# A change to a kernel

A Trainium2 kernel in raw Bass for eight cores. Each change is traced through the code before it is run; then its result is given, and at the end why.

## The inputs

From the reference program:

~~~python
D_MODEL = 1024
BATCH = 16
SEQ = 2048
DEPTH = 1
DEC_BATCH = 16
DEC_SEQ = 64
PAST_LEN = 4096
CHUNK = 64
N_MEM = 256
H_A = 8
DH_A = 64
BAND_CHUNKS = 8
WIN_A = BAND_CHUNKS * CHUNK
REL_CLIP = 128
H_B = 4
DH_B = 64
H_M = 4
DH_M = 128
D_A = H_A * DH_A
D_B = H_B * 2 * DH_B
D_M = H_M * DH_M
N_BRANCH = 3
D_IN = 3 * D_A + 3 * D_B + D_M + N_BRANCH * D_MODEL
D_FF = 2816
CONV_W = 3
Q_BLOCK = 128
EPS = 1e-6
NEG_INF = -1e30
def setup_inputs(seed: int = 0) -> dict:
    key = jax.random.key(seed)
    ks = iter(jax.random.split(key, 40))
    def nrm(shape, scale=1.0):
        return jax.random.normal(next(ks), shape, jnp.float32) * scale
    a_buf = min(WIN_A, PAST_LEN)
    return {
        "x_prompt": nrm((BATCH, SEQ, D_MODEL)),
        "x_sample": nrm((DEC_BATCH, DEC_SEQ, D_MODEL)),
        "mem_prompt": nrm((BATCH, N_MEM, D_MODEL)),
        "cache_a_k": nrm((DEPTH, DEC_BATCH, a_buf, H_A, DH_A)),
        "cache_a_v": nrm((DEPTH, DEC_BATCH, a_buf, H_A, DH_A)),
        "cache_b_k": nrm((DEPTH, DEC_BATCH, PAST_LEN, H_B, 2 * DH_B)),
        "cache_b_v": nrm((DEPTH, DEC_BATCH, PAST_LEN, H_B, 2 * DH_B)),
        "cache_mem_k": nrm((DEPTH, DEC_BATCH, N_MEM, H_M, DH_M)),
        "cache_mem_v": nrm((DEPTH, DEC_BATCH, N_MEM, H_M, DH_M)),
        "state_ffn_conv": nrm((DEPTH, DEC_BATCH, CONV_W - 1, D_FF)),
        "g_mix": 1.0 + nrm((DEPTH, D_MODEL), 0.02),
        "w_in": nrm((DEPTH, D_MODEL, D_IN), D_MODEL ** -0.5),
        "b_gate": nrm((DEPTH, N_BRANCH * D_MODEL), 0.02),
        "rel_bias": nrm((DEPTH, H_A, 2 * REL_CLIP + 1), 0.1),
        "lam_q": nrm((DEPTH, 2, DH_B), 0.1),
        "lam_k": nrm((DEPTH, 2, DH_B), 0.1),
        "g_sub": 1.0 + nrm((DEPTH, 2 * DH_B), 0.02),
        "g_mem": 1.0 + nrm((DEPTH, D_MODEL), 0.02),
        "w_mem_kv": nrm((DEPTH, D_MODEL, 2 * D_M), D_MODEL ** -0.5),
        "w_oa": nrm((DEPTH, D_A, D_MODEL), D_A ** -0.5),
        "w_ob": nrm((DEPTH, D_B, D_MODEL), D_B ** -0.5),
        "w_om": nrm((DEPTH, D_M, D_MODEL), D_M ** -0.5),
        "w_out": nrm((DEPTH, D_MODEL, D_MODEL), D_MODEL ** -0.5),
        "g_ffn": 1.0 + nrm((DEPTH, D_MODEL), 0.02),
        "w_up": nrm((DEPTH, D_MODEL, 2 * D_FF), D_MODEL ** -0.5),
        "w_conv": nrm((DEPTH, CONV_W, D_FF), CONV_W ** -0.5),
        "b_conv": nrm((DEPTH, D_FF), 0.02),
        "w_down": nrm((DEPTH, D_FF, D_MODEL), D_FF ** -0.5),
        "g_final": 1.0 + nrm((D_MODEL,), 0.02),
    }
~~~

## The kernel

This version passes the check below. Parts that the changes do not touch are left out, as marked.

~~~python
import numpy as np
from contextlib import ExitStack
import concourse.bass as bass
import concourse.mybir as mybir
from concourse.bass_utils import run_bass_kernel_spmd
F32 = mybir.dt.float32
BF16 = mybir.dt.bfloat16
AF = mybir.ActivationFunctionType
ALU = mybir.AluOpType
AX = mybir.AxisListType
D = 1024
KD = 8
SEQ = 2048
TS = 512
NSTEP = SEQ // TS
DFF = 2816
NFF = 22
LPAST = 4096
# ... lines 19 to 25 stand in the diff
        self.handle = handle
        self.count = 0
class Values:
# ... lines 29 to 39 left out
    def up(self, name, *events):
        s = self.sema(name)
        s.count += 1
        for ev in events:
            self.events[ev] = (name, s.count)
        return s.handle, 1
    def up_dma(self, name, *events):
        s = self.sema(name)
        s.count += 16
        for ev in events:
            self.events[ev] = (name, s.count)
        return s.handle, 16
# ... lines 52 to 55 left out
    def number(self, kind, key):
        of = self.numbers.setdefault(kind, {})
        of[key] = len(of)
        return of[key]
# ... lines 60 to 68 left out
    def wait_ge(self, *event):
        if self.values.known is None:
            return
        name, value = self.values.known.events[event]
        if self.passed.get(name, 0) < value:
            self.passed[name] = value
            self.e.wait_ge(self.values.sema(name).handle, value)
def build_nc():
    known = None
    for _ in range(2):
# ... lines 79 to 84 left out
def program(nc, es, v):
    pe, act, dve, pool, sp = [Engine(e, v) for e in (nc.tensor, nc.scalar, nc.vector, nc.gpsimd, nc.sync)]
    def din(name, shape):
        return nc.dram_tensor(name, list(shape), F32, kind="ExternalInput").ap()
    def dout(name, shape):
        return nc.dram_tensor(name, list(shape), F32, kind="ExternalOutput").ap()
    def sb(name, shape, dt):
        return es.enter_context(nc.sbuf_tensor("s_" + name, list(shape), dt))
    xp = din("xp", [2, SEQ, D]); xs = din("xs", [2, 64, D]); memp = din("memp", [2, 256, D])
# ... lines 94 to 100 left out
    g4 = din("g4", [4, 128, D])
# ... lines 102 to 119 left out
    biasB0 = sb("biasB0", [128, 2, 16], F32)
    rbfar = sb("rbfar", [128, 8], F32); nrb = sb("nrb", [128, 8], F32)
    bg = sb("bg", [128, 24], F32); wc = sb("wc", [128, NFF, 3], F32); bc = sb("bc", [128, NFF], F32)
    gsubs = sb("gsubs", [128, 1], F32); gsubr = sb("gsubr", [128, 128], F32); nlam = sb("nlam", [128, 1], F32); lams = sb("lams", [128, 2], F32)
# ... lines 124 to 130 stand in the diff
    omT = sb("omT", [128, 4, TS], BF16)
    oaT, obT = U[:, 12:16, :], U[:, 16:20, :]
    ring = sb("ring", [128, NRING, RING_COLS], BF16)
    pT = sb("pT", [128, 4, 2, 512], BF16)
    onorm = sb("onorm", [128, 2, 4, 128], BF16)
    zr = sb("zr", [128, 2, 8], F32); zl = sb("zl", [128, 2, 4], F32); ssb = sb("ssb", [128, 2, 4], F32)
    wk = sb("wk", [128, 6, 512], F32)
    abuf = sb("abuf", [128, 3, 514], F32)
    ahist = sb("ahist", [128, 2, NFF, 2], F32)
    stg = sb("stg", [128, 3, 512], F32)
    xn = sb("xn", [128, 2, D], BF16)
    stat = sb("stat", [128, 64], F32)
# ... lines 143 to 145 left out
    psall = es.enter_context(nc.psum_tensor("ps", [128, 8, 512], F32))
    ps = [psall[:, i, :] for i in range(8)]
    psT = ps[7].bitcast(BF16)
    qaT = lambda c: U[:, c, :]
    qbT = lambda h: U[:, 4 + h, :]
    qmT = lambda h: U[:, 8 + h, :]
    SAMPLE = 8
    prompt = lambda n: n < SAMPLE
# ... lines 154 to 182 stand in the diff
            return [(0, KD, 512, w_cols(w_in, i * 512, 512), 128, 512)]
        if kind == "mg":
            parts = [(512 * j, 4, 128, w_cols(w, i * 128, 128), 128, 128) for j, w in enumerate((w_oa, w_ob, w_om))]
            return parts + [(1536 + bb * 128, KD, 128, w_cols(w_in, 3584 + bb * 1024 + i * 128, 128), 128, 384) for bb in range(3)]
        if kind == "out":
            return [(0, KD, 512, w_cols(w_out, i * 512, 512), 128, 512)]
# ... lines 189 to 197 stand in the diff
        g = v.number("gemm", key)
        if g >= 7:
            pe.wait_ge("free", g - 7)
        return ps[g % 7]
# ... lines 202 to 205 left out
    def bank(key):
        return ps[v.of("gemm", key) % 7]
    def freed(key):
        return ("free", v.of("gemm", key))
# ... lines 210 to 212 left out
        kind, n, i = key[0], key[1], key[2]
# ... lines 214 to 219 left out
        return staged(key) and key[0] in ("tva", "tvb", "tmv")
    def t_norm(kind, n, i, tsz):
        u = norm_no[(kind, n, i)]
        w = v.number("bank7", ("norm", u))
        pe.wait_ge("xn", u)
        if w:
            pe.wait_ge("bank7", w - 1)
        for k in range(KD):
# ... lines 228 to 233 stand in the diff
        if kind in ("mix", "mem"):
            act.wait_ge("xin", kind, n, i)
# ... lines 236 to 245 stand in the diff
        act.wait_ge("lnq", u)
        act.e.activation(out=r, in_=r, func=AF.Exp, scale=-0.5).then_inc(*v.up("a_stat", ("rstd", u)))
    def a_hT(kind, n, i, c0, tsz):
        u = norm_no[(kind, n, i)]
        if by_act(i):
# ... lines 251 to 271 stand in the diff
        if by_act(key[2]):
            act.wait_ge("full", key)
            if s >= 3:
                act.wait_ge("stored", s - 3)
                if v.has("vcopy", s - 3):
                    act.wait_ge("vcopy", s - 3)
            act.e.activation(out=stg[0:tsz, s % 3, 0:ncol], in_=bk[0:tsz, 0:ncol], func=AF.Copy
                             ).then_inc(*v.up("a_stg", ("stg", s), ("ev", key), freed(key)))
        act.wait_ge("stg", s)
        act.e.dma_start(out=dst, in_=stg[0:tsz, s % 3, 0:ncol]).then_inc(*v.up_dma("stored%d" % (s % 3), ("stored", s)))
    def d_stage(key, bk, tsz, ncol):
        s = v.of("stg", key)
        if not by_act(key[2]):
            dve.wait_ge("full", key)
            if s >= 3:
                dve.wait_ge("stored", s - 3)
                if v.has("vcopy", s - 3):
                    dve.wait_ge("vcopy", s - 3)
            dve.e.tensor_copy(out=stg[0:tsz, s % 3, 0:ncol], in_=bk[0:tsz, 0:ncol]
                              ).then_inc(*v.up("d_stg", ("stg", s), ("ev", key), freed(key)))
    def p_copy(key, dst, tsz):
        s = v.of("stg", key)
        pool.wait_ge("stg", s)
        pool.e.tensor_copy(out=dst, in_=stg[0:tsz, s % 3, :].rearrange("p (h d) -> p h d", h=dst.shape[1])).then_inc(*v.up("p_vcopy", ("vcopy", s), ("vrow", key)))
    def t_fm(key, wv, c0, K, rhs, ncols, kpart=128):
        bk = begin(key)
        for k in range(K):
            m = pe.e.matmul(bk[:, 0:ncols], lhsT=wv[0:kpart, k, c0:c0 + 128], rhs=rhs(k), start=(k == 0), stop=(k == K - 1))
        m.then_inc(*v.up("pe_gemm", ("full", key)))
    def t_tm(key, lhs, tsz, wv, ncol, K, waits=None):
        bk = begin(key)
        for k in range(K):
            if waits is not None:
                pe.wait_ge(*waits(k))
            m = pe.e.matmul(bk[0:tsz, 0:ncol], lhsT=lhs(k), rhs=wv[:, k, 0:ncol], start=(k == 0), stop=(k == K - 1))
        m.then_inc(*v.up("pe_gemm", ("full", key)))
    def t_slot(n, key):
# ... lines 309 to 381 stand in the diff
        if kind == "kb":
            return kbT[:, c, (n % 4) * TS:(n % 4 + 1) * TS] if prompt(n) else kbT[:, c, 0:128]
        return U[:, {"qa": 0, "qb": 4, "qm": 8}[kind] + c, 0:ntok(n)]
# ... lines 385 to 388 left out
        if kind in ("tka", "tva"):
# ... lines 390 to 393 left out
        for kind, g in PROJ:
# ... lines 395 to 398 left out
    def t_proj(n):
        t_wait_hT("mix", n)
        for kind, g, fm, tm in proj_parts(n):
            t_slot(n, ("in", g))
            wv = wview(n, ("in", g), 0, KD, 512)
# ... lines 404 to 414 left out
        for kind, g, fm, tm in proj_parts(n):
# ... lines 416 to 430 left out
        for kind, g, fm, tm in proj_parts(n):
# ... lines 432 to 447 left out
        for kind in ("va", "vb"):
# ... lines 449 to 489 left out
    def t_qk(n, its, i):
        kind, h, kt, j, q0, q1, u, first, last = its[i]
        s = 2 * (i % 2)
        if i >= 2:
            pe.wait_ge("exp", n, i - 2)
# ... lines 495 to 501 stand in the diff
            for x in range(2):
                r = slice(64 * x, 64 * x + 64)
                kT = kaT[r, h, (kt % 8) * 128:(kt % 8) * 128 + 128] if kind == "A" else kbT[r, h, kt * 128:(kt + 1) * 128]
                m = pe.e.matmul(ps[s + x][:, q0:q1], lhsT=kT, rhs=U[r, h + (0 if kind == "A" else 4), q0:q1], start=True, stop=True)
        m.then_inc(*v.up("pe_qk", ("qk", n, i)))
    def t_pv(n, its, i, opened):
        kind, h, kt, j, q0, q1, u, first, last = its[i]
        w = v.number("pT", (n, i))
        if first:
            for b in range(O_BANKS[kind]):
                g = v.number("obank", (n, u, b))
                if g >= 3:
                    pe.wait_ge("ofree", g - 3)
        pe.wait_ge("p", n, i)
# ... lines 516 to 522 stand in the diff
                                start=fresh, stop=last, skip_group_check=True)
        m.then_inc(*v.up("pe_pv", ("pv", n, i), ("pfree", w), *([("o", n, u)] if last else [])))
# ... lines 525 to 531 left out
    def t_attn(n):
        its = items(n)
        all_free()
        for kind in ("ka", "kb"):
            for c in range(4):
                pe.wait_ge("ev", (kind, n, c))
        for kind in ("tva", "tvb"):
# ... lines 539 to 553 left out
    def a_exp(n, its, i):
        kind, h, kt, j, q0, q1, u, first, last = its[i]
# ... lines 556 to 569 left out
        c0, bias = (max(q0, 256), biasB0[:, 1, o:o + 1]) if h == 0 else (q0, biasB[:, h, o:o + 1])
# ... lines 571 to 584 left out
    def d_mask(n, its, i):
        kind, h, kt, j, q0, q1, u, first, last = its[i]
# ... lines 587 to 598 left out
        kind, h = UNITS[u]
# ... lines 600 to 664 left out
    def p_attn(n):
        its = items(n)
        for i, (kind, h, kt, j, q0, q1, u, first, last) in enumerate(its):
            if kind == "A" and j < 3:
                cc = 64 * (2 * j + 1)
# ... lines 670 to 686 left out
    def t_qk_m(its, i, tag, qc):
        kind, h, m, mt, q0, q1, u, first, last = its[i]
# ... lines 689 to 692 left out
    def t_pv_m(its, i, tag):
        kind, h, m, mt, q0, q1, u, first, last = its[i]
# ... lines 695 to 759 left out
        bb, kind, j = x
# ... lines 761 to 769 left out
    def a_kT(x):
        if by_act(k_no[x]):
            k_ready(act, x)
            dst, src = k_dst(x)
            act.e.activation(out=dst, in_=src, func=AF.Copy
                             ).then_inc(*v.up("a_kT", ("kT", k_no[x]), ("bank7", v.of("bank7", ("k", x)))))
    def d_kT(x):
        if not by_act(k_no[x]):
            k_ready(dve, x)
            dst, src = k_dst(x)
            dve.e.tensor_copy(out=dst, in_=src).then_inc(*v.up("d_kT", ("kT", k_no[x]), ("bank7", v.of("bank7", ("k", x)))))
    def p_kin(x):
        bb, kind, j = x
        q = k_no[x]
        src = {"A": cak, "B": cbk, "M": cmk}[kind][bb, j * 128:(j + 1) * 128, :]
# ... lines 785 to 795 left out
        src = {"A": cav, "B": cbv}[kind][bb, j * 128:(j + 1) * 128, :]
# ... lines 797 to 799 left out
    def t_sA(bb):
# ... lines 801 to 812 left out
        for j in range(5):
            last, nk = j == 4, 64 if j == 4 else 128
# ... lines 815 to 836 left out
            for h in range(8):
                vv = va[0:64, bb, h, 0:64] if last else vtile[:, v_no[x] % 2, h * 64:(h + 1) * 64]
# ... lines 839 to 841 left out
            pe.e.matmul(ps[1][:, 0:512], lhsT=ones[0:nk, :], rhs=pS(w)[0:nk, 0:512], start=(j == 0), stop=last,
                        skip_group_check=True
# ... lines 844 to 883 left out
    def t_sB(bb):
        qc = bb * 64
        def qk(kt):
            last, nk = kt == 32, 64 if kt == 32 else 128
# ... lines 888 to 904 left out
        def pv(kt):
            last, nk = kt == 32, 64 if kt == 32 else 128
# ... lines 907 to 913 left out
            for h in range(4):
                for m in range(2):
                    g = m * 4 + h
                    vv = vb[0:64, bb, h, 0:128] if last else vtile[:, v_no[x] % 2, h * 128:(h + 1) * 128]
                    pe.e.matmul(ps[0][:, g * 64:(g + 1) * 64], lhsT=vv, rhs=pS(w)[0:nk, g * 64:(g + 1) * 64],
                                start=(kt == 0 and g == 0), stop=last, skip_group_check=True)
            pe.e.matmul(ps[1][:, 0:512], lhsT=ones[0:nk, :], rhs=pS(w)[0:nk, 0:512], start=(kt == 0), stop=last,
                        skip_group_check=True
                        ).then_inc(*v.up("pe_pv", ("pfree", w), ("soz", "B", bb, kt), *([] if last else [("vuse", v_no[x])])))
        qk(0)
        for kt in range(33):
# ... lines 925 to 931 left out
        for kt in range(33):
# ... lines 933 to 954 left out
        for kt in range(33):
# ... lines 956 to 1005 left out
    def t_merge(n):
# ... lines 1007 to 1009 left out
        for f in range(8):
# ... lines 1011 to 1015 left out
            elif f == 0:
                for bb in range(2):
                    pe.wait_ge("dout", ("sb", bb), 3)
# ... lines 1019 to 1025 left out
        so = [wview(n, ("out", cg), 0, KD, 512) for cg in range(2)]
        for cg in range(2):
            t_slot(n, ("out", cg))
# ... lines 1029 to 1034 stand in the diff
        c = ntok(n)
        for f in range(8):
            for bb in range(3):
                key = ("gt", n, f, bb)
                act.wait_ge("full", key)
# ... lines 1040 to 1045 left out
                act.e.activation(out=wk[:, (f % 2) * 3 + bb, 0:c], in_=bank(key)[:, 0:c], func=AF.Sigmoid,
                                 bias=bg[:, bb * 8 + f:bb * 8 + f + 1]).then_inc(*v.up("a_gate", ("gate", n, f, bb), freed(key)))
    def d_merge(n):
        c = ntok(n)
        for f in range(8):
            for bb, kind in enumerate(("oa", "ob", "om")):
# ... lines 1052 to 1054 left out
                dve.wait_ge("full", key)
                dve.e.tensor_tensor(out=g, in0=bank(key)[:, 0:c], in1=g, op=ALU.mult).then_inc(*v.up("d_gate", ("gmul", n, f, bb), freed(key)))
        for i, (c0, tsz) in enumerate(tiles(n)):
# ... lines 1058 to 1066 stand in the diff
        for f in range(8):
            g = [wk[:, (f % 2) * 3 + bb, 0:c] for bb in range(3)]
            pool.wait_ge("gmul", n, f, 1)
            pool.e.tensor_tensor(out=g[0], in0=g[0], in1=g[1], op=ALU.add).then_inc(*v.up("p_m", ("m01", n, f)))
            pool.wait_ge("gmul", n, f, 2)
            pool.wait_ge("m01", n, f)
# ... lines 1073 to 1090 stand in the diff
                v.number("stg", key)
                bk = begin(key)
                pe.wait_ge("hist", n, NFF - 1, hb)
# ... lines 1094 to 1110 stand in the diff
            if c >= 3:
                act.wait_ge("conv", n, c - 3)
                act.wait_ge("hist", n, c - 3, segs(n)[-1][2])
            elif n:
                act.wait_ge("conv", n - 1, NFF - 3 + (c - (NFF % 3)) % 3)
                act.wait_ge("hist", n - 1, NFF - 1, segs(n - 1)[-1][2])
            for q0, m, hb in segs(n):
                a0 = q0 + 2 * hb + 2
                x = act.e.activation(out=abuf[:, s, a0:a0 + m], in_=bank(key)[:, q0:q0 + m], func=AF.Copy)
            x.then_inc(*v.up("a_up", ("a", n, c), freed(key)))
            act.wait_ge("conv", n, c)
            r = wk[:, 3 + c % 3, 0:ntok(n)]
            act.e.activation(out=r, in_=r, func=AF.Gelu_apprx_tanh).then_inc(*v.up("a_gelu", ("gelu", n, c)))
        if last_t(n) or not prompt(n):
            for _, _, hb in segs(n):
                key = ("cs", n, hb)
                s = v.of("stg", key)
                act.wait_ge("full", key)
                act.wait_ge("stored", s - 3)
                if v.has("vcopy", s - 3):
                    act.wait_ge("vcopy", s - 3)
                act.e.activation(out=stg[0:NFF, s % 3, 0:256], in_=bank(key)[0:NFF, 0:256], func=AF.Copy
                                 ).then_inc(*v.up("a_stg", ("stg", s), freed(key)))
                act.wait_ge("stg", s)
# ... lines 1135 to 1143 stand in the diff
            dve.wait_ge("head", n, c)
            if c < 3:
                dve.wait_ge("m", n, 7)
            for q0, m, hb in segs(n):
                a0 = q0 + 2 * hb
                r = wk[:, 3 + c % 3, q0:q0 + m]
                dve.e.tensor_scalar(out=r, in0=abuf[:, s, a0 + 2:a0 + 2 + m], scalar1=wc[:, c, 2:3], scalar2=bc[:, c:c + 1],
                                    op0=ALU.mult, op1=ALU.add).then_inc(*v.up("d_conv", ("conv0", n, c, hb)))
                dve.wait_ge("conv0", n, c, hb)
                dve.e.scalar_tensor_tensor(out=r, in0=abuf[:, s, a0 + 1:a0 + 1 + m], scalar=wc[:, c, 1:2], in1=r,
                                           op0=ALU.mult, op1=ALU.add).then_inc(*v.up("d_conv", ("conv1", n, c, hb)))
                dve.wait_ge("conv1", n, c, hb)
                dve.e.scalar_tensor_tensor(out=r, in0=abuf[:, s, a0:a0 + m], scalar=wc[:, c, 0:1], in1=r,
                                           op0=ALU.mult, op1=ALU.add).then_inc(*v.up("d_conv", ("conv", n, c)))
            key = ("ug", n, c)
            dve.wait_ge("gelu", n, c)
# ... lines 1160 to 1174 stand in the diff
                pool.wait_ge("conv", n, c - 3)
            elif n:
                pool.wait_ge("conv", n - 1, NFF - 3 + (c - (NFF % 3)) % 3)
# ... lines 1178 to 1188 left out
    def a_fin(n):
        for i, (c0, tsz) in enumerate(tiles(n)):
            a_stats("fin", n, i, tsz)
            act.wait_ge("yfin", n, i)
            dst = y_p[n // 4, (n % 4) * TS + c0:(n % 4) * TS + c0 + tsz, :] if prompt(n) else y_s[i, :, :]
            act.e.dma_start(out=dst, in_=xt[0:tsz, i, :]).then_inc(*v.up_dma("stored_y%d" % i, ("stored_y", n, i)))
    def d_fin(n):
# ... lines 1196 to 1209 stand in the diff
            p_cast.done += 1
            if idx >= 4:
                pool.wait_ge("cast", idx - 4)
            for c0, K, ncol, src, np_, cs in slot_parts(slot_keys[idx]):
                dst = wscr[idx, 0:np_, c0:c0 + K * cs].rearrange("p (k c) -> p k c", k=K)[:, :, 0:ncol]
                pool.e.dma_start(out=dst, in_=src).then_inc(*v.up_dma("cast%d" % (idx % 4), ("cast", idx)))
    p_cast.done = 0
    def s_setup():
        for name, dst, src in (("identf", identf, ident_d[:, :]), ("rbfar", rbfar, rbfar_d[:, :]), ("bg", bg, bgT[:, :]),
# ... lines 1219 to 1223 left out
            sp.e.dma_start(out=out, in_=src).then_inc(*v.up_dma("const", ("const",), ("gain", "mem", 0)))
        for h in range(8):
            if h >= 4:
                sp.wait_ge("strip", h - 4)
            sp.e.dma_start(out=wk[:, 2 + h % 4, :], in_=relT_d[:, h, 0:512]).then_inc(*v.up_dma("rel%d" % (h % 4), ("rel", h)))
            sp.e.dma_start(out=abuf[:, 0, (h % 4) * 128:(h % 4) * 128 + 128], in_=relT_d[:, h, 512:640]
                           ).then_inc(*v.up_dma("rel%d" % (h % 4), ("rel", h)))
        sp.e.dma_start(out=gb[:, 0, :], in_=g4[0, :, :]).then_inc(*v.up_dma("gain0", ("gain", "mix", 0)))
        sp.e.dma_start(out=gb[:, 1, :], in_=g4[2, :, :]).then_inc(*v.up_dma("gain1", ("gain", "ffn", 0)))
# ... lines 1233 to 1239 left out
    def d_setup():
# ... lines 1241 to 1267 left out
        dve.e.tensor_scalar(out=nlam[:], in0=nlam[:], scalar1=-LAM_INIT, scalar2=None, op0=ALU.add).then_inc(*v.up("d_set", ("setup_d",)))
# ... lines 1269 to 1282 left out
    def tensor_program():
        pe.wait_ge("ident")
        pe.wait_ge("const")
# ... lines 1286 to 1295 stand in the diff
            else:
                for bb in range(2):
                    t_sA(bb)
                    t_sB(bb)
                    t_sM(bb)
            t_merge(n)
            t_ffn(n)
# ... lines 1303 to 1313 stand in the diff
            else:
                for bb in range(2):
                    a_sA(bb)
                    a_sB(bb)
                    a_sM(bb)
            a_merge(n)
            a_ffn(n)
            a_fin(n)
# ... lines 1322 to 1331 stand in the diff
            else:
                for bb in range(2):
                    d_sA(bb)
# ... lines 1335 to 1339 left out
    def gpsimd_program():
        p_setup()
        for n in range(9):
            if prompt(n) and n % 4 == 0:
                if n:
# ... lines 1345 to 1351 stand in the diff
            else:
                p_sample()
            p_merge(n)
            p_ffn(n)
            p_fin(n)
    def sync_program():
        s_setup()
        for w, (n, key) in enumerate(loads):
            if w >= NRING:
                sp.wait_ge("slot", w - NRING)
# ... lines 1362 to 1367 stand in the diff
                    sp.e.dma_start(out=sa_v[i, 0:448, :], in_=cav[i, 64:512, :]).then_inc(*v.up_dma("stored_c", ("stored_c",)))
            if (n, key) == (8, ("in", 1)):
                sp.wait_ge("full", ("cs", 7, 0))
                sp.e.dma_start(out=ahist[:, :, :, :], in_=sconvT[:, :, :, :]).then_inc(*v.up_dma("hist_in", ("hist_in",)))
        for s in range(3):
            sp.wait_ge("stored", max(x for x in range(v.count("stg")) if x % 3 == s))
        for i in range(4):
            sp.wait_ge("stored_y", 8 if i < 2 else 7, i)
        sp.wait_ge("stored_c")
# ... lines 1377 to 1382 left out
def kernel(x_prompt, x_sample, mem_prompt, cache_a_k, cache_a_v, cache_b_k, cache_b_v,
# ... lines 1384 to 1390 left out
    g4 = f(np.stack([np.tile(np.asarray(g).reshape(1, D), (128, 1)) for g in (g_mix[0], g_mem[0], g_ffn[0], g_final)]))
# ... lines 1392 to 1415 left out
        m.update(xp=f(x_prompt[sl]), xs=f(x_sample[sl]), memp=f(mem_prompt[sl]),
                 cak=f(np.asarray(cache_a_k[0, sl]).reshape(2, 512, 512)), cav=f(np.asarray(cache_a_v[0, sl]).reshape(2, 512, 512)),
                 cbk=f(np.asarray(cache_b_k[0, sl]).reshape(2, LPAST, 512)), cbv=f(np.asarray(cache_b_v[0, sl]).reshape(2, LPAST, 512)),
                 cmk=f(np.asarray(cache_mem_k[0, sl]).reshape(2, 256, 512)), cmv=f(np.asarray(cache_mem_v[0, sl]).reshape(2, 256, 512)),
                 sconvT=f(np.asarray(state_ffn_conv[0, sl]).reshape(2, 2, NFF, 128).transpose(3, 0, 2, 1)))
# ... lines 1421 to 1434 left out
~~~

## The check

Each version is built for the chip and then run in the instruction-level simulator with its race detector on. The run must end, and the outputs must be finite and agree with the reference within bounds. A version can fail by a data race, a semaphore race, a deadlock, NaN or inf, wrong values, a read of memory that it has not written, or a refusal by the build. The simulator fills memory that was never written with NaN and refuses most reads of bytes that still belong to an earlier tile. The race detector takes semaphore waits and drains, with what follows from them, as order. Queue order serves between TensorE's matmuls and transposes, except in the row-tile case below; on another engine it does not order a compute instruction's write after an earlier compute instruction's read, whatever the distance. It also counts as data races, when nothing orders them, two engines on one PSUM bank and 32-partition quadrant, reads included; two matmuls from different row tiles of one tiling mode into one bank and quadrant; and two Pool instructions in which different Q7 cores both read or both write the same 16 partitions, the cores being counted from each operand's start partition. A wait on an engine's compute instruction covers its earlier compute instructions. Most reads of SBUF or PSUM bytes last written under another tensor's name are refused, padding included.

## Change 1, to the kernel above

~~~diff
--- before.py
+++ after.py
@@ -19,7 +19,7 @@
 EPS = 1e-6
 LAM_INIT = 0.2
 NRING = 3
-RING_COLS = 5632
+RING_COLS = 4608
 SLOPES = [2.0 ** (-8.0 * (h + 1) / 4.0) for h in range(4)]
 class Signal:
     def __init__(self, handle):
@@ -124,7 +124,7 @@
     gb = sb("gb", [128, 3, D], F32)
     kbT = sb("kbT", [128, 4, SEQ], BF16); vb = sb("vb", [128, 16, 4, 130], BF16)
     kaT = sb("kaT", [128, 4, 1024], BF16); va = sb("va", [128, 8, 8, 66], BF16)
-    mkT = sb("mkT", [128, 4, 256], BF16); mv = sb("mv", [128, 2, 4, 130], BF16)
+    mkT = sb("mkT", [128, 4, 512], BF16); mv = sb("mv", [128, 4, 4, 130], BF16)
     xt = sb("xt", [128, 4, D], F32)
     hT = sb("hT", [128, KD, TS], BF16)
     U = sb("U", [128, NFF, TS], BF16)
@@ -154,29 +154,29 @@
     ntok = lambda n: TS if prompt(n) else 128
     tiles = lambda n: [(i * 128, 128) for i in range(4)] if prompt(n) else [(0, 64), (64, 64)]
     last_t = lambda n: prompt(n) and n % 4 == 3
-    norms = []
-    loads = []
+    DN_K = ((0, 8), (8, 16), (16, 22))
+    norms = [("mem", 0, i) for i in range(4)] + [("mix", 0, i) for i in range(4)]
+    loads = [(("mem", 0), ("mem", 0)), (("mem", 0), ("mem", 1))]
     PROJ = (("ka", 1), ("kb", 4), ("va", 2), ("vb", 5), ("qa", 0), ("qb", 3), ("qm", 6))
     for n in range(9):
-        if n % 4 == 0 and prompt(n):
-            norms += [("mem", n // 4, i) for i in range(2)]
-            loads += [(("mem", n // 4), ("mem", 0)), (("mem", n // 4), ("mem", 1))]
-        for kind in ("mix", "ffn", "fin"):
-            norms += [(kind, n, i) for i in range(len(tiles(n)))]
+        norms += [("ffn", n, i) for i in range(len(tiles(n)))]
+        if n < SAMPLE:
+            norms += [("mix", n + 1, i) for i in range(len(tiles(n + 1)))]
+        norms += [("fin", n, i) for i in range(len(tiles(n)))]
         loads += [(n, ("in", g)) for _, g in PROJ] + [(n, ("mg", f)) for f in range(8)]
         loads += [(n, ("out", g)) for g in range(2)] + [(n, ("up", c)) for c in range(NFF // 2)]
-        loads += [(n, ("dn", g)) for g in range(4)]
+        loads += [(n, ("dn", cg, part)) for cg in range(2) for part in range(3)]
     norm_no = {key: u for u, key in enumerate(norms)}
     load_no = {key: w for w, key in enumerate(loads)}
-    slot_keys = [key for _, key in loads[:34]]
+    slot_keys = [key for _, key in loads[:36]]
     slot_no = {key: i for i, key in enumerate(slot_keys)}
     tr_before = lambda u: [w for w in range(u - 2, -1, -2) if norms[w][0] != "fin"][:1]
-    wscr = nc.dram_tensor("wscr", [len(slot_keys), 128, RING_COLS], BF16, kind="Internal").ap()
+    wscr = nc.dram_tensor("wscr", [len(slot_keys), 128, RING_COLS + 256], BF16, kind="Internal").ap()
     def w_cols(W, c0, ncol):
         return W.rearrange("(k p) c -> p k c", p=128)[:, :, c0:c0 + ncol]
     w_down_v = w_down.rearrange("(k p) c -> p k c", p=128)
     def slot_parts(key):
-        kind, i = key
+        kind, i = key[:2]
         if kind == "mem":
             return [(0, KD, 512, w_cols(w_mem, i * 512, 512), 128, 512)]
         if kind == "in":
@@ -189,9 +189,12 @@
         if kind == "up":
             return [(0, KD, 256, w_cols(w_up, i * 256, 256), 128, 256),
                     (2048, KD, 256, w_cols(w_up, DFF + i * 256, 256), 128, 256)]
-        return [(0, NFF, 256, w_down_v[:, :, i * 256:(i + 1) * 256], 128, 256)]
+        k0, k1 = DN_K[key[2]]
+        return [(0, k1 - k0, 512, w_down_v[:, k0:k1, i * 512:(i + 1) * 512], 128, 512)]
     def slot_cols(key):
-        return {"mem": 4096, "in": 4096, "mg": 4608, "out": 4096, "up": 4096, "dn": 5632}[key[0]]
+        if key[0] == "dn":
+            return 512 * (DN_K[key[2]][1] - DN_K[key[2]][0])
+        return {"mem": 4096, "in": 4096, "mg": 4608, "out": 4096, "up": 4096}[key[0]]
     def wview(n, key, c0, K, ncol):
         return ring[:, load_no[(n, key)] % NRING, c0:c0 + K * ncol].rearrange("p (k c) -> p k c", k=K)
     def begin(key):
@@ -228,6 +231,25 @@
             m = pe.e.transpose(out=psT[:, k * 128:k * 128 + tsz], in_=xn[0:tsz, u % 2, k * 128:(k + 1) * 128],
                                identity=ident[0:tsz, 0:tsz])
         m.then_inc(*v.up("pe_tr", ("tr", u)))
+    ahead = [(n, i) for n in range(1, 9) for i in range(len(tiles(n)))]
+    ahead_no = {key: k for k, key in enumerate(ahead)}
+    def x_rows(kind, n, i):
+        if kind == "mix" and n:
+            s = ahead_no[(n, i)] % 3
+            return wk[:, 2 * s:2 * s + 2, :].rearrange("p a c -> p (a c)")
+        return xt[:, i, :]
+    def s_ahead(n, i):
+        k = ahead_no[(n, i)]
+        if k >= 3:
+            pn, pi = ahead[k - 3]
+            sp.wait_ge("xn", norm_no[("mix", pn, pi)])
+        for f in (6, 7):
+            sp.wait_ge("m", n - 1, f)
+        if k % 3:
+            sp.wait_ge("ffn", n - 1, NFF - 1)
+        c0, tsz = tiles(n)[i]
+        src = xp[n // 4, (n % 4) * TS + c0:(n % 4) * TS + c0 + tsz, :] if prompt(n) else xs[i, :, :]
+        sp.e.dma_start(out=x_rows("mix", n, i)[0:tsz, :], in_=src).then_inc(*v.up_dma("ahead%d" % (k % 3), ("xin", "mix", n, i)))
     def a_stats(kind, n, i, tsz):
         u = norm_no[(kind, n, i)]
         r = stat[0:tsz, u % 32:u % 32 + 1]
@@ -236,10 +258,10 @@
         elif kind == "ffn":
             act.wait_ge("res1", n, i, 1)
         else:
-            act.wait_ge("res2", n, i, 3)
+            act.wait_ge("res2", n, i, 1)
         for w in tr_before(u):
             act.wait_ge("tr", w)
-        act.e.activation(out=xn[0:tsz, u % 2, :], in_=xt[0:tsz, i, :], func=AF.Square, scale=1.0 / 32.0,
+        act.e.activation(out=xn[0:tsz, u % 2, :], in_=x_rows(kind, n, i)[0:tsz, :], func=AF.Square, scale=1.0 / 32.0,
                          accum_out=r).then_inc(*v.up("a_stat", ("ssq", u)))
         act.wait_ge("ssq", u)
         act.e.activation(out=r, in_=r, func=AF.Ln, bias=EPS, scale=1.0).then_inc(*v.up("a_stat", ("lnq", u)))
@@ -251,21 +273,23 @@
             act.wait_ge("tr", u)
             act.e.activation(out=hT[:, :, c0:c0 + tsz], in_=psT.rearrange("p (k c) -> p k c", k=KD)[:, :, 0:tsz],
                              func=AF.Copy).then_inc(*v.up("a_hT", ("hT", u), ("bank7", v.of("bank7", ("norm", u)))))
-    def d_hT(kind, n, i, c0, tsz):
+    def d_xn(kind, n, i, tsz):
         u = norm_no[(kind, n, i)]
         dve.wait_ge("rstd", u)
-        dve.wait_ge("gain", kind, n if kind == "mem" else n // 4 if kind == "fin" else 0)
+        dve.wait_ge("gain", kind, 0)
         g = {"mix": 0, "ffn": 1, "mem": 2}[kind]
         for w in tr_before(u):
             dve.wait_ge("tr", w)
-        dve.e.scalar_tensor_tensor(out=xn[0:tsz, u % 2, :], in0=xt[0:tsz, i, :], scalar=stat[0:tsz, u % 32:u % 32 + 1],
+        dve.e.scalar_tensor_tensor(out=xn[0:tsz, u % 2, :], in0=x_rows(kind, n, i)[0:tsz, :], scalar=stat[0:tsz, u % 32:u % 32 + 1],
                                    in1=gb[0:tsz, g, :], op0=ALU.mult, op1=ALU.mult).then_inc(*v.up("d_xn", ("xn", u)))
+    def d_hT(kind, n, i, c0, tsz):
+        u = norm_no[(kind, n, i)]
         if not by_act(i):
             dve.wait_ge("tr", u)
             dve.e.tensor_copy(out=hT[:, :, c0:c0 + tsz], in_=psT.rearrange("p (k c) -> p k c", k=KD)[:, :, 0:tsz]
                               ).then_inc(*v.up("d_hT", ("hT", u), ("bank7", v.of("bank7", ("norm", u)))))
     def t_wait_hT(kind, n):
-        for i in range(2 if kind == "mem" else len(tiles(n))):
+        for i in range(4 if kind == "mem" else len(tiles(n))):
             pe.wait_ge("hT", norm_no[(kind, n, i)])
     def a_stage(key, bk, tsz, ncol, dst):
         s = v.of("stg", key)
@@ -309,73 +333,65 @@
         pe.wait_ge("ring", load_no[(n, key)])
     def t_slot_done(n, key):
         v.also("pe_gemm", ("slot", load_no[(n, key)]))
-    def t_mem(b):
-        for i in range(2):
-            t_norm("mem", b, i, 128)
-        t_wait_hT("mem", b)
-        t_slot(("mem", b), ("mem", 0))
-        wv = wview(("mem", b), ("mem", 0), 0, KD, 512)
+    def t_mem():
+        for i in range(4):
+            t_norm("mem", 0, i, 128)
+        t_wait_hT("mem", 0)
+        t_slot(("mem", 0), ("mem", 0))
+        wv = wview(("mem", 0), ("mem", 0), 0, KD, 512)
         for c in range(4):
-            t_fm(("mk", b, c), wv, c * 128, KD, lambda k: hT[:, k, 0:256], 256)
-        for i in range(2):
-            v.number("stg", ("tmk", b, i))
-            t_tm(("tmk", b, i), lambda k: hT[:, k, i * 128:(i + 1) * 128], 128, wv, 512, KD)
-        t_slot_done(("mem", b), ("mem", 0))
-        t_slot(("mem", b), ("mem", 1))
-        wv = wview(("mem", b), ("mem", 1), 0, KD, 512)
-        for i in range(2):
-            v.number("stg", ("tmv", b, i))
-            t_tm(("tmv", b, i), lambda k: hT[:, k, i * 128:(i + 1) * 128], 128, wv, 512, KD)
-        t_slot_done(("mem", b), ("mem", 1))
-    def a_mem(b):
-        for i in range(2):
-            a_stats("mem", b, i, 128)
-            a_hT("mem", b, i, i * 128, 128)
+            t_fm(("mk", 0, c), wv, c * 128, KD, lambda k: hT[:, k, :], 512)
+        for i in range(4):
+            v.number("stg", ("tmk", 0, i))
+            t_tm(("tmk", 0, i), lambda k: hT[:, k, i * 128:(i + 1) * 128], 128, wv, 512, KD)
+        t_slot_done(("mem", 0), ("mem", 0))
+        t_slot(("mem", 0), ("mem", 1))
+        wv = wview(("mem", 0), ("mem", 1), 0, KD, 512)
+        for i in range(4):
+            v.number("stg", ("tmv", 0, i))
+            t_tm(("tmv", 0, i), lambda k: hT[:, k, i * 128:(i + 1) * 128], 128, wv, 512, KD)
+        t_slot_done(("mem", 0), ("mem", 1))
+    def a_mem():
+        for i in range(4):
+            a_stats("mem", 0, i, 128)
+            a_hT("mem", 0, i, i * 128, 128)
         for c in (0, 2):
-            act.wait_ge("full", ("mk", b, c))
-            act.e.activation(out=mkT[:, c, :], in_=bank(("mk", b, c))[:, 0:256], func=AF.Copy
-                             ).then_inc(*v.up("a_ev", ("ev", ("mk", b, c)), freed(("mk", b, c))))
+            act.wait_ge("full", ("mk", 0, c))
+            act.e.activation(out=mkT[:, c, :], in_=bank(("mk", 0, c))[:, :], func=AF.Copy
+                             ).then_inc(*v.up("a_ev", ("ev", ("mk", 0, c)), freed(("mk", 0, c))))
         for kind, out in (("tmk", pm_k), ("tmv", pm_v)):
-            for i in range(2):
-                a_stage((kind, b, i), bank((kind, b, i)), 128, 512, out[b, i * 128:(i + 1) * 128, :])
-    def d_mem(b):
-        for i in range(2):
-            d_hT("mem", b, i, i * 128, 128)
+            for i in range(4):
+                a_stage((kind, 0, i), bank((kind, 0, i)), 128, 512, out[i // 2, (i % 2) * 128:(i % 2 + 1) * 128, :])
+    def d_mem():
+        for i in range(4):
+            d_xn("mem", 0, i, 128)
+            d_hT("mem", 0, i, i * 128, 128)
         for c in (1, 3):
-            dve.wait_ge("full", ("mk", b, c))
-            dve.e.tensor_copy(out=mkT[:, c, :], in_=bank(("mk", b, c))[:, 0:256]
-                              ).then_inc(*v.up("d_ev", ("ev", ("mk", b, c)), freed(("mk", b, c))))
+            dve.wait_ge("full", ("mk", 0, c))
+            dve.e.tensor_copy(out=mkT[:, c, :], in_=bank(("mk", 0, c))[:, :]
+                              ).then_inc(*v.up("d_ev", ("ev", ("mk", 0, c)), freed(("mk", 0, c))))
         for kind in ("tmk", "tmv"):
-            for i in range(2):
-                d_stage((kind, b, i), bank((kind, b, i)), 128, 512)
-    def p_mem(b):
-        if b:
-            pool.wait_ge("yfin", 3, 3)
-            pool.e.dma_start(out=gb[:, 2, :], in_=g4[1, :, :]).then_inc(*v.up_dma("gain2", ("gain", "mem", b)))
-        for i in range(2):
-            if b:
-                pool.wait_ge("stored_y", 3, i)
-            pool.e.dma_start(out=xt[:, i, :], in_=memp[b, i * 128:(i + 1) * 128, :]
-                             ).then_inc(*v.up_dma("xin%d" % i, ("xin", "mem", b, i)))
+            for i in range(4):
+                d_stage((kind, 0, i), bank((kind, 0, i)), 128, 512)
+    def p_mem():
+        for i in range(4):
+            pool.e.dma_start(out=xt[:, i, :], in_=memp[i // 2, (i % 2) * 128:(i % 2 + 1) * 128, :]
+                             ).then_inc(*v.up_dma("xin%d" % i, ("xin", "mem", 0, i)))
         p_cast(7)
-        pool.wait_ge("xn", norm_no[("mem", b, 1)])
-        pool.e.dma_start(out=gb[:, 2, :], in_=g4[3, :, :]).then_inc(*v.up_dma("gain2", ("gain", "fin", b)))
-        if b == 0:
-            for i in range(4):
-                p_load_x(0, i)
-        else:
-            for i in range(4):
-                p_load_x(4, i)
-        for i in range(2):
-            p_copy(("tmv", b, i), mv[:, i, :, 0:128], 128)
+        pool.wait_ge("xn", norm_no[("mem", 0, 3)])
+        pool.e.dma_start(out=gb[:, 2, :], in_=g4[3, :, :]).then_inc(*v.up_dma("gain2", ("gain", "fin", 0)))
+        for i in range(4):
+            p_load_x(0, i)
+        for i in range(4):
+            p_copy(("tmv", 0, i), mv[:, i, :, 0:128], 128)
     def p_load_x(n, i):
         c0, tsz = tiles(n)[i]
         src = xp[n // 4, (n % 4) * TS + c0:(n % 4) * TS + c0 + tsz, :] if prompt(n) else xs[i, :, :]
-        if n % 4 == 0 and prompt(n) and i < 2:
-            pool.wait_ge("xn", norm_no[("mem", n // 4, i)])
-        elif n:
+        if n == 0:
+            pool.wait_ge("xn", norm_no[("mem", 0, i)])
+        else:
             pool.wait_ge("stored_y", n - 1, i)
-        pool.e.dma_start(out=xt[0:tsz, i, :], in_=src).then_inc(*v.up_dma("xin%d" % i, ("xin", "mix", n, i)))
+        pool.e.dma_start(out=xt[0:tsz, i, :], in_=src).then_inc(*v.up_dma("xin%d" % i, ("xres", n, i), *([("xin", "mix", 0, i)] if n == 0 else [])))
     def fm_dst(kind, n, c):
         if kind == "ka":
             return kaT[:, c, (n % 2) * TS:(n % 2) * TS + TS] if prompt(n) else kaT[:, c, 0:128]
@@ -495,7 +511,7 @@
         if kind == "M":
             pe.wait_ge("ev", ("qm", n, h))
             for x in range(2):
-                m = pe.e.matmul(ps[s + x][:, 0:TS], lhsT=mkT[:, h, x * 128:(x + 1) * 128], rhs=U[:, 8 + h, :], start=True, stop=True)
+                m = pe.e.matmul(ps[s + x][:, 0:TS], lhsT=mkT[:, h, (2 * (n // 4) + x) * 128:(2 * (n // 4) + x + 1) * 128], rhs=U[:, 8 + h, :], start=True, stop=True)
         else:
             if first:
                 pe.wait_ge("ev", ("qa" if kind == "A" else "qb", n, h))
@@ -516,7 +532,7 @@
         for x in range(2):
             for qt in range(q0 // 128, q1 // 128):
                 b, c0 = o_block(kind, qt, x)
-                vv = {"A": lambda: va[:, kt % 8, 2 * h + x, 0:65], "B": lambda: vb[:, kt, h, 0:129], "M": lambda: mv[:, x, h, 0:129]}[kind]()
+                vv = {"A": lambda: va[:, kt % 8, 2 * h + x, 0:65], "B": lambda: vb[:, kt, h, 0:129], "M": lambda: mv[:, 2 * (n // 4) + x, h, 0:129]}[kind]()
                 fresh = (u, b) not in opened
                 opened.add((u, b))
                 m = pe.e.matmul(o_bank(n, u, b)[:, c0:c0 + vv.shape[1]], lhsT=pT[:, w % 4, x, qt * 128:(qt + 1) * 128], rhs=vv,
@@ -1029,6 +1045,8 @@
         for i, (c0, tsz) in enumerate(tiles(n)):
             for cg in range(2):
                 t_tm(("out", n, i, cg), lambda k: U[:, k, c0:c0 + tsz], tsz, so[cg], 512, KD, waits=lambda k: ("m", n, k))
+            if i >= 2:
+                t_norm("ffn", n, i - 2, tsz)
         for cg in range(2):
             t_slot_done(n, ("out", cg))
     def a_merge(n):
@@ -1058,9 +1076,17 @@
             for cg in range(2):
                 key = ("out", n, i, cg)
                 r = xt[0:tsz, i, cg * 512:(cg + 1) * 512]
+                dve.wait_ge("xres", n, i)
                 dve.wait_ge("full", key)
                 dve.e.tensor_tensor(out=r, in0=bank(key)[0:tsz, 0:512], in1=r, op=ALU.add
                                     ).then_inc(*v.up("d_res", ("res1", n, i, cg), freed(key)))
+            if i:
+                d_xn("ffn", n, i - 1, tsz)
+        if prompt(n):
+            d_hT("ffn", n, 1, *tiles(n)[1])
+        last = len(tiles(n)) - 1
+        d_xn("ffn", n, last, tsz)
+        d_hT("ffn", n, last, *tiles(n)[last])
     def p_merge(n):
         c = ntok(n)
         p_cast(24)
@@ -1073,18 +1099,38 @@
             pool.e.tensor_tensor(out=U[:, f, 0:c], in0=g[0], in1=g[2], op=ALU.add).then_inc(*v.up("p_m", ("m", n, f)))
     def segs(n):
         return [(0, TS, 0)] if prompt(n) else [(0, 64, 0), (64, 64, 1)]
+    def t_up(n, keys, c0, c1):
+        for kind, cc in keys:
+            key = (kind, n, cc)
+            t_slot(n, ("up", cc // 2))
+            if c0 == 0:
+                begin(key)
+            wv = wview(n, ("up", cc // 2), 0 if kind == "ua" else 2048, KD, 256)
+            for k in range(KD):
+                m = pe.e.matmul(bank(key)[:, c0:c1], lhsT=wv[:, k, (cc % 2) * 128:(cc % 2 + 1) * 128], rhs=hT[:, k, c0:c1],
+                                start=(k == 0), stop=(k == KD - 1), skip_group_check=True)
+            if c1 == ntok(n):
+                m.then_inc(*v.up("pe_gemm", ("full", key)))
+                if kind == "ug" and cc % 2:
+                    t_slot_done(n, ("up", cc // 2))
     def t_ffn(n):
         c = ntok(n)
-        for i, (c0, tsz) in enumerate(tiles(n)):
-            t_norm("ffn", n, i, tsz)
-        t_wait_hT("ffn", n)
-        for cp in range(NFF // 2):
-            key = ("up", cp)
-            t_slot(n, key)
-            for cc in range(2):
-                t_fm(("ua", n, cp * 2 + cc), wview(n, key, 0, KD, 256), cc * 128, KD, lambda k: hT[:, k, 0:c], c)
-                t_fm(("ug", n, cp * 2 + cc), wview(n, key, 2048, KD, 256), cc * 128, KD, lambda k: hT[:, k, 0:c], c)
-            t_slot_done(n, key)
+        groups = [(kind, cc) for cc in range(NFF) for kind in ("ua", "ug")]
+        if prompt(n):
+            for i in range(2):
+                pe.wait_ge("hT", norm_no[("ffn", n, i)])
+            t_up(n, groups[0:3], 0, 256)
+            t_norm("ffn", n, 2, 128)
+            t_up(n, groups[3:6], 0, 256)
+            t_norm("ffn", n, 3, 128)
+            t_wait_hT("ffn", n)
+            t_up(n, groups[0:6], 256, 512)
+            t_up(n, groups[6:], 0, 512)
+        else:
+            for i in range(2):
+                t_norm("ffn", n, i, 64)
+            t_wait_hT("ffn", n)
+            t_up(n, groups, 0, c)
         if last_t(n) or not prompt(n):
             for _, _, hb in segs(n):
                 key = ("cs", n, hb)
@@ -1094,17 +1140,32 @@
                 for j in range(2):
                     m = pe.e.transpose(out=bk[0:NFF, j * 128:(j + 1) * 128], in_=ahist[:, hb, :, j], identity=identf[:, :])
                 m.then_inc(*v.up("pe_gemm", ("full", key)))
-        for cg in range(4):
-            key = ("dn", cg)
-            t_slot(n, key)
-            for i, (c0, tsz) in enumerate(tiles(n)):
-                t_tm(("dn", n, cg, i), lambda k: U[:, k, c0:c0 + tsz], tsz, wview(n, key, 0, NFF, 256), 256, NFF,
-                     waits=lambda k: ("ffn", n, k))
-            t_slot_done(n, key)
+        nxt = tiles(n + 1) if n < SAMPLE else []
+        for cg in range(2):
+            for part, (k0, k1) in enumerate(DN_K):
+                t_slot(n, ("dn", cg, part))
+                wv = wview(n, ("dn", cg, part), 0, k1 - k0, 512)
+                for i, (c0, tsz) in enumerate(tiles(n)):
+                    key = ("dn", n, cg, i)
+                    if part == 0:
+                        begin(key)
+                    for k in range(k0, k1):
+                        pe.wait_ge("ffn", n, k)
+                        m = pe.e.matmul(bank(key)[0:tsz, :], lhsT=U[:, k, c0:c0 + tsz], rhs=wv[:, k - k0, :], start=(k == 0), stop=(k == NFF - 1))
+                    if part == 2:
+                        m.then_inc(*v.up("pe_gemm", ("full", key)))
+                if part < 2:
+                    m.then_inc(*v.up("pe_gemm", ("dn_part", n, cg, part)))
+                t_slot_done(n, ("dn", cg, part))
+                i = 3 * cg + part - 1
+                if 0 <= i < len(nxt):
+                    t_norm("mix", n + 1, i, nxt[i][1])
     def a_ffn(n):
         for i, (c0, tsz) in enumerate(tiles(n)):
             a_stats("ffn", n, i, tsz)
-            a_hT("ffn", n, i, c0, tsz)
+            if i:
+                a_hT("ffn", n, i - 1, *tiles(n)[i - 1])
+        a_hT("ffn", n, len(tiles(n)) - 1, *tiles(n)[-1])
         for c in range(NFF):
             key, s = ("ua", n, c), c % 3
             act.wait_ge("full", key)
@@ -1135,9 +1196,14 @@
                 dst = (pconv[n // 4] if prompt(n) else sconv[hb]).rearrange("j (c p) -> c j p", p=128)
                 act.e.dma_start(out=dst, in_=stg[0:NFF, s % 3, 0:256].rearrange("c (j p) -> c j p", j=2)
                                 ).then_inc(*v.up_dma("stored%d" % (s % 3), ("stored", s)))
+        nxt = tiles(n + 1) if n < SAMPLE else []
+        for i, (c0, tsz) in enumerate(nxt):
+            a_stats("mix", n + 1, i, tsz)
+            if i:
+                a_hT("mix", n + 1, i - 1, *nxt[i - 1])
+        if nxt:
+            a_hT("mix", n + 1, len(nxt) - 1, *nxt[-1])
     def d_ffn(n):
-        for i, (c0, tsz) in enumerate(tiles(n)):
-            d_hT("ffn", n, i, c0, tsz)
         for c in range(NFF):
             s = c % 3
             dve.wait_ge("a", n, c)
@@ -1160,15 +1226,29 @@
             dve.wait_ge("full", key)
             dve.e.tensor_tensor(out=U[:, c, 0:ntok(n)], in0=bank(key)[:, 0:ntok(n)], in1=wk[:, 3 + c % 3, 0:ntok(n)], op=ALU.mult
                                 ).then_inc(*v.up("d_ffn", ("ffn", n, c), freed(key)))
-        for cg in range(4):
+        nxt = tiles(n + 1) if n < SAMPLE else []
+        def res2(cg):
             for i, (c0, tsz) in enumerate(tiles(n)):
                 key = ("dn", n, cg, i)
-                r = xt[0:tsz, i, cg * 256:(cg + 1) * 256]
+                r = xt[0:tsz, i, cg * 512:(cg + 1) * 512]
                 dve.wait_ge("full", key)
-                dve.e.tensor_tensor(out=r, in0=bank(key)[0:tsz, 0:256], in1=r, op=ALU.add
+                dve.e.tensor_tensor(out=r, in0=bank(key)[0:tsz, 0:512], in1=r, op=ALU.add
                                     ).then_inc(*v.up("d_res", ("res2", n, i, cg), freed(key)))
+        for i in range(min(2, len(nxt))):
+            d_xn("mix", n + 1, i, nxt[i][1])
+        if nxt:
+            d_hT("mix", n + 1, 0, *nxt[0])
+            if len(nxt) > 2:
+                d_xn("mix", n + 1, 2, nxt[2][1])
+            d_hT("mix", n + 1, 1, *nxt[1])
+        res2(0)
+        for i in range(2, len(nxt)):
+            if i > 2:
+                d_xn("mix", n + 1, i, nxt[i][1])
+            d_hT("mix", n + 1, i, *nxt[i])
+        res2(1)
     def p_ffn(n):
-        p_cast(33)
+        p_cast(35)
         for c in range(NFF):
             s = c % 3
             if c >= 3:
@@ -1196,14 +1276,13 @@
         for i, (c0, tsz) in enumerate(tiles(n)):
             u = norm_no[("fin", n, i)]
             dve.wait_ge("rstd", u)
-            dve.wait_ge("gain", "fin", min(n // 4, 1))
+            dve.wait_ge("gain", "fin", 0)
             dve.e.scalar_tensor_tensor(out=xt[0:tsz, i, :], in0=xt[0:tsz, i, :], scalar=stat[0:tsz, u % 32:u % 32 + 1],
                                        in1=gb[0:tsz, 2, :], op0=ALU.mult, op1=ALU.mult).then_inc(*v.up("d_fin", ("yfin", n, i)))
     def p_fin(n):
-        if n % 4 != 3 or n == 7:
-            if n < 8:
-                for i in range(len(tiles(n + 1))):
-                    p_load_x(n + 1, i)
+        if n < 8:
+            for i in range(len(tiles(n + 1))):
+                p_load_x(n + 1, i)
     def p_cast(upto):
         while p_cast.done < min(upto + 1, len(slot_keys)):
             idx = p_cast.done
@@ -1286,10 +1365,10 @@
         pe.wait_ge("setup_d")
         pe.wait_ge("setup_p")
         for n in range(9):
-            if prompt(n) and n % 4 == 0:
-                t_mem(n // 4)
-            for i, (c0, tsz) in enumerate(tiles(n)):
-                t_norm("mix", n, i, tsz)
+            if n == 0:
+                t_mem()
+                for i in range(4):
+                    t_norm("mix", n, i, 128)
             t_proj(n)
             if prompt(n):
                 t_attn(n)
@@ -1303,11 +1382,11 @@
     def scalar_program():
         a_setup()
         for n in range(9):
-            if prompt(n) and n % 4 == 0:
-                a_mem(n // 4)
-            for i, (c0, tsz) in enumerate(tiles(n)):
-                a_stats("mix", n, i, tsz)
-                a_hT("mix", n, i, c0, tsz)
+            if n == 0:
+                a_mem()
+                for i, (c0, tsz) in enumerate(tiles(n)):
+                    a_stats("mix", n, i, tsz)
+                    a_hT("mix", n, i, c0, tsz)
             a_proj(n)
             if prompt(n):
                 a_attn(n)
@@ -1322,10 +1401,11 @@
     def vector_program():
         d_setup()
         for n in range(9):
-            if prompt(n) and n % 4 == 0:
-                d_mem(n // 4)
-            for i, (c0, tsz) in enumerate(tiles(n)):
-                d_hT("mix", n, i, c0, tsz)
+            if n == 0:
+                d_mem()
+                for i, (c0, tsz) in enumerate(tiles(n)):
+                    d_xn("mix", n, i, tsz)
+                    d_hT("mix", n, i, c0, tsz)
             d_proj(n)
             if prompt(n):
                 d_attn(n)
@@ -1345,7 +1425,8 @@
                     pool.wait_ge("full", ("cs", 3, 0))
                     pool.e.memset(ahist[:, 0, :, :], 0.0).then_inc(*v.up("p_set", ("hist0",)))
                     pool.wait_ge("hist0")
-                p_mem(n // 4)
+                else:
+                    p_mem()
             p_proj(n)
             if prompt(n):
                 p_attn(n)
@@ -1362,6 +1443,15 @@
             idx, c = slot_no[key], slot_cols(key)
             sp.wait_ge("cast", idx)
             sp.e.dma_start(out=ring[:, w % NRING, 0:c], in_=wscr[idx, :, 0:c]).then_inc(*v.up_dma("ring%d" % (w % NRING), ("ring", w)))
+            if n != ("mem", 0) and n < SAMPLE:
+                nxt = len(tiles(n + 1))
+                if key == ("up", 4) and ahead_no[(n + 1, 0)] % 3 == 0:
+                    s_ahead(n + 1, 0)
+                if key == ("dn", 0, 2):
+                    for i in range(1 if ahead_no[(n + 1, 0)] % 3 == 0 else 0, min(3, nxt)):
+                        s_ahead(n + 1, i)
+                if key == ("dn", 1, 0) and nxt > 3:
+                    s_ahead(n + 1, 3)
             if (n, key) == (8, ("in", 5)):
                 for i in range(2):
                     sp.e.dma_start(out=sa_k[i, 0:448, :], in_=cak[i, 64:512, :]).then_inc(*v.up_dma("stored_c", ("stored_c",)))
~~~

### Trace

1. Hunks in order.
- `RING_COLS` 5632 to 4608.
- `mkT` and `mv` double, to hold both batches.
- `norms`/`loads` reordered: one mem block, mix n+1 between ffn n and fin n, and "dn" as six loads.
- `wscr` row is `RING_COLS + 256`; `slot_parts`/`slot_cols` handle dn parts.
- `x_rows`/`s_ahead`: next x goes into `wk`, with semaphores `ahead0..2`.
- `a_stats` reads `x_rows` and waits `res2 ... 1`.
- `d_hT` split into `d_xn` and `d_hT`.
- mem functions work on four tiles; `p_load_x` signals `xres`.
- Attention M operands are indexed by `n // 4`.
- `t_merge`/`d_merge` start the ffn norms; `t_up` does half-column groups.
- `t_ffn`, `a_ffn`, `d_ffn` interleave mix n+1 norms with dn; `p_cast(35)`, `p_fin`, the engine programs and SP issue follow.

2. Space and slot counts. Per partition the ring falls by 3·1024·2 = 6144 bytes; `mkT` adds 2048 and `mv` 2080. The total falls. First-round loads: 2+7+8+2+11+6 = 36, matching `loads[:36]` and `p_cast(35)`. An mg part slices to 1536+256+8·384 = 4864 = 4608+256 before `[:, :, 0:ncol]`; its last real column is 4608. dn parts take 4096, 4096 and 3072. Every column read was cast.

3. Mem at start. Four `mk` groups with 512 fp32 columns each fill one bank. Staging runs s=0..7; s=7 waits `vcopy` 4. Pool reaches that copy after `p_cast(7)`, `xn` of mem 3 and `p_load_x(0,i)`, each of which waits only on mem norms. No cycle. `gb[:,2]` is rewritten after `xn` of mem 3, the gain's last mem reader. x tile i replaces memory tile i after `xn` of mem i. Does n=4 read the right halves? Index `2 * (n // 4) + x` gives tiles 2 and 3, filled by `mv[:, i, ...]` and by `mkT[:, c, :]`. The pad fill of `mv` and the waits in lines 539 to 553 are left out; nothing printed contradicts them.

4. Can the ahead DMA overwrite live `wk`? Slot 0 is rows 0,1; slot 1 is 2,3; slot 2 is 4,5. Gates f=6 use rows 0..2 and f=7 rows 3..5. `sp.wait_ge("m", n - 1, f)` for both covers the Pool reads and, through `gmul`, the DVE and ACT writes. FFN uses rows 3..5, and slots 1 and 2 also wait `("ffn", n - 1, NFF - 1)`, which covers all earlier conv, gelu and product work. Slot 0 loaded at ("up",4) touches no FFN row. Closed.

5. Reuse of an ahead slot. For n+1=1, k=0..3 gives slots 0,1,2,0; tile 3 waits `xn` of tile 0, which itself followed the Square through `rstd`. For n+1=2, k=4..7 gives 1,2,0,1. For the sample, k=28 and 29 give slots 1 and 2. The same wait keeps two DMAs from being in flight on one `ahead` semaphore. The later gate writes into `wk` come after `full` of gt, hence after hT and `xn` of mix. Closed.

6. Could SP block itself? At ("dn",1,0), tile 3 waits `xn(mix n+1,0)`. DVE does that before any res2; ACT does its statistics after gelu and any cs staging. Neither needs dn loads beyond those issued. At ("dn",0,2), `ffn 21` needs only the up loads, already issued. No cycle.

7. The merge/ffn norm chain, prompt. PE: out 0,1,2, norm 0, out 3, norm 1. DVE: res1(0), res1(1), xn0, res1(2), xn1, res1(3), xn2, hT1, xn3, hT3. `xn2` waits `tr` of norm 0, which PE issues before out 3. `xn3` waits `tr` of norm 1, needing bank 7 freed by tile 0's copy on ACT, which precedes its stats 2. PE then runs three half groups, norm 2, three more, norm 3. hT3 needs norm 3, which needs ACT's hT2 only. The six begins wait out groups 1..6, freed by res1 before xn3. It advances.

8. DVE calls `d_hT` only for ffn tiles 1 and 3 (1 in the sample). Does tile 0 or 2 lose its copy? `by_act` is defined in left-out lines; `for c in (0, 2)` on ACT fits an even split, and `a_hT` is called for every tile. Not settled by print, but nothing opposes it.

9. hT overlap. Half groups read columns 0:256 while tiles 2 and 3 write 256:512. Writing tiles 0,1 follows their transposes, and those follow all gt matmuls on the PE queue. Mix n+1 likewise transposes after every up matmul. Closed.

10. Half groups in PSUM. ua0, ug0, ua1, ug1, ua2, ug2 take six banks. The second half begins with `start` in the same bank: the Trainium skill says this clears bits, not data, and the first half is complete, so its values stay. `full` is incremented only when `c1 == ntok(n)`. Slots up0 and up1 stay resident together in a three-slot ring; up0 is released at ug1 in the second pass.

11. dn accumulation. Four banks stay open over three weight parts; `start` is k=0 only, each tile in its own bank, and bank 7 takes the transposes. The eighth group (cg 1, tile 3) waits the first dn bank, freed by `res2(0)`. DVE reaches that after hT1, whose transposes follow cg 0 part 2. Mix 2 and 3 transposes follow cg 1 parts 0 and 1; `xn3` comes after `res2(0)` and needs `tr` of mix 1. `dn_part` increments put slot completion on the last matmul of that part. No cycle.

12. `xn` parity. Blocks are 4,4,4, so u−2 keeps parity; ffn(1,0) skips fin(0,2) and fin(0,0) and waits mix(1,2). In the sample, ffn(8,1) skips fin(7,3) and fin(7,1) to mix(8,1). `stat` repeats after 32 norms, more than two steps. Safe.

13. Residuals. `xt` for n+1 loads after `stored_y`; res1 now waits `xres`, so early norms reading `wk` do not lose that order. fin waits res2 of cg 1, and res2(0) precedes it on DVE. Output columns 0:512 and 512:1024 cover D. For n=8 `nxt` is empty and both res2 calls still run.

14. The riskiest access is the ahead DMA into `wk` rows 2..5; `sp.wait_ge("ffn", n - 1, NFF - 1)` with the two `m` waits closes it. Residual risk sits in left-out lines (`by_act`, waits on mem keys for n=4..7). The forecast is a pass.

Verdict before the run: it passes the check (chance of passing: 81 in 100).

### Result

The version passed the check. It also gave the right result on a Trainium2 chip.

## Why change 1 passed

A near version deadlocked:

~~~text
DeadlockException: Deadlock detected!
simulate(): machine quiescent with 5 timeline(s) still parked — deadlock:
  Core 0: PE waits for DVE, DVE waits for PE.
  Core 0: PE is stuck at I-1360 (EventSemaphore, just before kernel.py:231): m_d_xn (Sem104) is 8 and must be >= 9. DVE I-27648 (TensorScalarPtr, kernel.py:283) would add 1, but comes 6 instructions after I-27642, where DVE is stuck; 63 more instructions would add to it.
[cut]
~~~

From that version to this one:

~~~diff
--- before.py
+++ after.py
@@ -1081,4 +1081,11 @@
                 dve.e.tensor_tensor(out=r, in0=bank(key)[0:tsz, 0:512], in1=r, op=ALU.add
                                     ).then_inc(*v.up("d_res", ("res1", n, i, cg), freed(key)))
+            if i:
+                d_xn("ffn", n, i - 1, tsz)
+        if prompt(n):
+            d_hT("ffn", n, 1, *tiles(n)[1])
+        last = len(tiles(n)) - 1
+        d_xn("ffn", n, last, tsz)
+        d_hT("ffn", n, last, *tiles(n)[last])
     def p_merge(n):
         c = ntok(n)
@@ -1157,5 +1164,7 @@
         for i, (c0, tsz) in enumerate(tiles(n)):
             a_stats("ffn", n, i, tsz)
-            a_hT("ffn", n, i, c0, tsz)
+            if i:
+                a_hT("ffn", n, i - 1, *tiles(n)[i - 1])
+        a_hT("ffn", n, len(tiles(n)) - 1, *tiles(n)[-1])
         for c in range(NFF):
             key, s = ("ua", n, c), c % 3
@@ -1174,11 +1183,4 @@
             r = wk[:, 3 + c % 3, 0:ntok(n)]
             act.e.activation(out=r, in_=r, func=AF.Gelu_apprx_tanh).then_inc(*v.up("a_gelu", ("gelu", n, c)))
-        nxt = tiles(n + 1) if n < SAMPLE else []
-        for i, (c0, tsz) in enumerate(nxt):
-            a_stats("mix", n + 1, i, tsz)
-            if i:
-                a_hT("mix", n + 1, i - 1, *nxt[i - 1])
-        if nxt:
-            a_hT("mix", n + 1, len(nxt) - 1, *nxt[-1])
         if last_t(n) or not prompt(n):
             for _, _, hb in segs(n):
@@ -1195,8 +1197,12 @@
                 act.e.dma_start(out=dst, in_=stg[0:NFF, s % 3, 0:256].rearrange("c (j p) -> c j p", j=2)
                                 ).then_inc(*v.up_dma("stored%d" % (s % 3), ("stored", s)))
+        nxt = tiles(n + 1) if n < SAMPLE else []
+        for i, (c0, tsz) in enumerate(nxt):
+            a_stats("mix", n + 1, i, tsz)
+            if i:
+                a_hT("mix", n + 1, i - 1, *nxt[i - 1])
+        if nxt:
+            a_hT("mix", n + 1, len(nxt) - 1, *nxt[-1])
     def d_ffn(n):
-        for i, (c0, tsz) in enumerate(tiles(n)):
-            d_xn("ffn", n, i, tsz)
-            d_hT("ffn", n, i, c0, tsz)
         for c in range(NFF):
             s = c % 3
~~~

The easiest place to break is the merge, where PE issues `t_norm("ffn", n, i - 2, tsz)` between the out matmuls. `t_norm` starts with `pe.wait_ge("xn", u)`, so norm 0 must be met before out 3 is issued. In the passing version `d_merge` runs `d_xn("ffn", n, i - 1, tsz)` after each `res1` with `i` above 0: xn 0 follows res1(1) and xn 1 follows res1(2), and neither needs out 3.

The near version had these calls only at the head of `d_ffn`, after all four res1. The message says PE needs `m_d_xn` at 9 and it is 8: four mem plus four mix, so the ninth is ffn tile 0 of n=0. DVE's I-27648 would add it, but DVE stands at I-27642, six instructions before. The message has DVE waiting for PE. Counting back from I-27648 through `d_xn` (its gain and `rstd` waits) and res1(3) (two adds, each behind a `full` wait), I-27642 is the first `full` wait for out 3, which PE issues after norm 0. The rule is the code's: each engine passes its waits in program order.

The base kernel was safe because `t_ffn` held the ffn norms after all out matmuls.

The trace in hindsight. The forecast was right. Step 7 decided it: its order "res1(1), xn0, res1(2), xn1, res1(3)" is what the near version lacked. One clause there is false: norm 3 "needs ACT's hT2 only"; `t_norm` also waits `xn` of tile 3, which DVE makes just before hT 3, so the chain still advances. Step 8 rested on the left-out `by_act`, and step 3 on left-out pad-fill and wait lines; the pass settles both for the simulator, and the chip gave the right result. A clause of step 3 is false too: `p_cast(7)` does not wait on mem norms but on its own earlier cast DMAs, `pool.wait_ge("cast", idx - 4)`, which closes no cycle. Step 6 noted ACT's mix statistics come after cs staging without naming the risk: in the near version, for n=3, cs staging followed all mix tiles, while dn(cg 1, tile 2) needs the cs bank before mix 2 is transposed. Likely a second cycle, not run.

To carry over. When a transpose is moved up between matmul groups on PE, check that the other engine makes its input before that engine's own wait on a later group of the same sequence.
